# A change to a kernel

A Trainium2 kernel in raw Bass. Each change is traced through the code before it is run; then its result is given, and at the end why.

## The inputs

From the reference program:

~~~python
D_MODEL = 1024
BATCH = 1
SEQ = 256
DEPTH = 1
DEC_BATCH = 8
DEC_SEQ = 1
PAST_LEN = 1024
PAGE_SIZE = 128
HEAD_DIM = 64
A_HEADS = 8
A_WIDTH = A_HEADS * HEAD_DIM
A_DECAY_RANK = 64
A_ICLR_RANK = 64
A_GATE_RANK = 128
A_GN_EPS = 64e-5
B_HEADS = 8
B_KV_HEADS = 2
B_GROUP = B_HEADS // B_KV_HEADS
B_WIDTH = B_HEADS * HEAD_DIM
KV_WIDTH = B_KV_HEADS * HEAD_DIM
CMP_BLOCK = 32
CMP_HIDDEN = 128
SEL_BLOCK = 64
SEL_RATIO = SEL_BLOCK // CMP_BLOCK
TOP_N = 16
WINDOW = 512
Q_BLOCK = 128
FORCE_SCORE = 1e4
N_BUCKETS = 32
MAX_EXACT = N_BUCKETS // 2
MAX_DISTANCE = 1024
N_EXPERTS = 32
TOP_K = 4
D_FF = 1024
SWIGLU_ALPHA = 1.702
SWIGLU_LIMIT = 7.0
MOE_CHUNK = 128
NORM_EPS = 1e-6
NEG_INF = -1e30
A_COLS = (A_WIDTH, A_WIDTH, A_WIDTH, A_DECAY_RANK, A_ICLR_RANK, A_GATE_RANK)
A_PROJ = 3 * A_WIDTH + A_DECAY_RANK + A_ICLR_RANK + A_GATE_RANK
B_PROJ = B_WIDTH + 6 * KV_WIDTH + 3 * B_HEADS
GATE_PROJ = 2 * D_MODEL
MIX_COLS = (A_PROJ, B_PROJ, GATE_PROJ)
~~~

The reference program's inputs, by name, type and shape:

~~~text
x_prompt: float32 [1, 256, 1024]
x_sample: float32 [8, 1, 1024]
cache_cmp_kv: float32 [1, 80, 128, 2, 2, 64]
cache_sel_kv: float32 [1, 80, 128, 2, 2, 64]
state_win_kv: float32 [1, 8, 512, 2, 2, 64]
state_rwkv: float32 [1, 8, 8, 64, 64]
state_rwkv_shift: float32 [1, 8, 1792]
page_table: int32 [8, 8]
norm_attn: float32 [1, 1024]
w_in: float32 [1, 1024, 5144]
mu_shift: float32 [1, 1792]
w0: float32 [1, 512]
w_decay_up: float32 [1, 64, 512]
a0: float32 [1, 512]
w_iclr_up: float32 [1, 64, 512]
w_gate_up: float32 [1, 128, 512]
k_k: float32 [1, 512]
k_a: float32 [1, 512]
r_k: float32 [1, 8, 64]
ln_x_w: float32 [1, 512]
ln_x_b: float32 [1, 512]
pe_cmp_k: float32 [1, 32, 64]
pe_cmp_v: float32 [1, 32, 64]
w_cmp_k1: float32 [1, 2048, 128]
w_cmp_k2: float32 [1, 128, 64]
w_cmp_v1: float32 [1, 2048, 128]
w_cmp_v2: float32 [1, 128, 64]
rel_bias: float32 [32, 8]
w_br_a: float32 [1, 512, 1024]
w_br_b: float32 [1, 512, 1024]
w_out: float32 [1, 1024, 1024]
norm_ffn: float32 [1, 1024]
w_router: float32 [1, 1024, 32]
b_router: float32 [1, 32]
w_up: float32 [1, 32, 1024, 2048]
b_up: float32 [1, 32, 2048]
w_down: float32 [1, 32, 1024, 1024]
b_down: float32 [1, 32, 1024]
norm_final: float32 [1024]
~~~

## The kernel

This version passes the check below. Parts that the changes do not touch are left out, as marked.

~~~python
import math
from contextlib import ExitStack
import numpy as np
import concourse.bass as bass
from concourse import mybir
F32 = mybir.dt.float32
BF16 = mybir.dt.bfloat16
I32 = mybir.dt.int32
U32 = mybir.dt.uint32
ALU = mybir.AluOpType
ACT = mybir.ActivationFunctionType
AX = mybir.AxisListType.X
P = 128
D = 1024
KD = D // P
TP, TS = 256, 8
T = TP + TS
TILES = [(0, P), (P, P), (TP, TS)]
HD = 64
AP_COLS = 1792
NA_T = AP_COLS // P
# ... lines 22 to 43 left out
def shape_constants():
# ... lines 45 to 67 left out
    one_b[0:TS] = used.T & (np.arange(TS)[:, None] == (i // 32 + 4 * (i // 8 % 2))[None, :])
# ... lines 69 to 78 left out
def build(nc, a, o, scratch):
    ctx = ExitStack()
    with ctx:
# ... lines 82 to 106 left out
        psum = ctx.enter_context(nc.psum_tensor("bank", [P, 8, 512], F32))
        banks = [psum[:, i, :] for i in range(8)]
        masks = sb(ctx, "masks", [P, 3 * P + 11 * CH])
        ident, mean_m, ones_m = (masks[:, P * j:P * j + P] for j in range(3))
# ... lines 111 to 114 left out
        after = P
# ... lines 116 to 176 left out
        def cmp_weights(sp, dst, late, done, paced=False):
# ... lines 178 to 183 left out
        def filled(bank, n):
            for _ in range(n):
                nc.tensor.matmul(bank[:, 0:2 * P], ident, masks[:, 0:2 * P], start=True, stop=True)
# ... lines 187 to 189 left out
        def rwkv():
# ... lines 191 to 205 left out
            with ExitStack() as st:
                ps = sb(st, "shifted", [P, NA_T, T])
# ... lines 208 to 218 left out
        def project(ps, ar, q, wc, av, br, vt, ktt, r, k, v):
            with nc.Block() as block, ExitStack() as st:
# ... lines 221 to 229 left out
                omm, mp = sb(st, "one_minus_mu", [P, NA_T]), sb(st, "prev_times_mu", [P, NA_T, TS])
                wsm = sb(st, "sample_decay", [P, 4, TS])
                flat = lambda z: z[:].rearrange("p a b c -> p (a b c)")
                shift_rows = flat(av)[0:TS, 0:AP_COLS]
                shift_out = flat(br)[0:9, 0:AP_COLS]
                small_rows = pT[0:TS, 0:12, :].rearrange("p a b -> p (a b)")[:, 0:6 * 512].rearrange("p (a b) -> p a b", a=6)
                sqk = ar[:, 1]
                groups = [[12, 13], *([j, j + 1] for j in (4, 6, 0, 2, 8, 10, 18, 20, 22, 14, 16)), [GT]]
                tiles = [j for ts in groups for j in ts]
                group_of = {j: g for g, ts in enumerate(groups) for j in ts}
                c_of = lambda j: P * j
                n_of = lambda j: 24 if j == GT else P
                aux = (0, 1, 6, 7)
                x_in = [sem(f"x_in{t}") for t in range(3)]
                const_in, prm_in, prm2_in, sh_in, lw_in, ca_in = (sem(z) for z in ("const_in", "prm_in", "prm2_in", "rw_shift_in", "rw_w_in", "carry_in"))
                w_in = [sem(f"w_in{i}") for i in range(3)]
                sq, root = sem("squares"), sem("roots")
                prmT, pv, hTp, hT_ok = sem("prm_turned"), sem("prev_turned"), sem("h_turned"), sem("h_ready")
                proj, evict = sem("proj_done"), sem("proj_evicted")
                ps_ok, lin, lora, lev = Signal("lora_shift_done"), sem("lora_in_ready"), sem("lora_done"), sem("lora_evicted")
                sq_ok, kkn = sem("kk_squares_ready"), sem("kk_sum_done")
                pre, exps, pv_read = Signal("cum_ready"), sem("exps_done"), Signal("prev_read")
                kvp, kv_ok, shp, sh_ok = sem("kv_turned"), sem("kv_ready"), sem("shift_turned"), sem("shift_ready")
                sh_out = sem("shift_stored")
                smr, smp, sm_ok, sm_st = Signal("sample_ready"), sem("sample_turned"), sem("sample_rows_ready"), sem("sample_stored")
                tin, tokp, tk_a, tk_d = Signal("tok_inputs_ready"), sem("tok_turned"), sem("tok_ready_act"), sem("tok_ready_dve")
                kks = sem("kk_sums_read")
                pages, cols8 = sb(st, "pages", [P, 2], I32), sb(st, "cols8", [P, 8])
# ... lines 258 to 264 stand in the diff
                id_in, ag_in, diag_ok, sc_done, sc_ok = (sem("norm_" + n) for n in ("ident_in", "gain_in", "diag_ready", "scale_done", "scale_ready"))
                set_ok, hA_d, hA_a = sem("norm_consts_set"), sem("raw_h_dve"), sem("raw_h_act")
# ... lines 267 to 275 stand in the diff
                            sp.dma_start(masks[:, P:], a["c_masks"][:, P:]).then_inc(const_in, 16)
                        if g >= 3:
                            sp.wait_ge(proj, sum(len(ts2) for ts2 in groups[:g - 2]))
                        sp.dma_start(w[:, g % 3, :, 0:n],
                                     a["w_in"][0][:, c_of(ts[0]):c_of(ts[0]) + n].rearrange("(k p) n -> p k n", p=P)).then_inc(w_in[g % 3], 16)
                    for t in range(2):
                        sp.dma_start(pages[:, t:t + 1],
                                     bass.AP(a["page_table"].tensor, 32 * t, [[1, 32], [0, 4], [1, 1]])).then_inc(pg_in, 16)
                    sp.dma_start(cols8[:], a["c_cols"][:, 4:12]).then_inc(pg_in, 16)
                    sp.wait_ge(kv_ok, 6)
                    for b, name in enumerate(("cmp", "sel", "win")):
                        for t in range(2):
                            sp.dma_start(o[name + "_p"][0, 0, P * t:P * t + P].rearrange("t a g d -> t (a g d)"),
                                         kvtok[:, t, 256 * b:256 * b + 256]).then_inc(outs.sem, 16)
                        dst = o["win_s"][0, :, 511] if name == "win" else o[name + "_s"][0, :, 0]
                        sp.dma_start(dst.rearrange("t a g d -> t (a g d)"),
                                     kvtok[0:TS, 2, 256 * b:256 * b + 256]).then_inc(outs.sem, 16)
                    outs.n += 16 * 9
                    sp.wait_ge(sm_ok, 6)
                    sp.dma_start(scratch["rwkv_in"].rearrange("c b n -> b c n"), small_rows).then_inc(sm_st, 16)
                    sp.wait_ge(sm_st, 16)
                @block.gpsimd
                def _(pool):
# ... lines 299 to 303 left out
                    for kc in range(KD):
                        if kc == 0:
                            pool.wait_ge(sc_ok, 1)
                            pool.wait_ge(hA_d, 1 + KD // 2)
                            pool.wait_ge(hA_a, KD // 2)
                        nc.gpsimd.tensor_tensor(hT[:, kc, :], hA[:, kc, :], scale[:], ALU.mult).then_inc(hT_ok, 1)
# ... lines 310 to 314 left out
                def _(act):
                    act.dma_start(attn_gain[:], a["norm_attn"][0].rearrange("(k p) -> p k", p=P), allow_slow_non_contiguous=True).then_inc(ag_in, 16)
                    for name, n in (("ln_x_w", 4), ("ln_x_b", 4), ("norm_ffn", 8), ("pe_cmp_k", 16), ("pe_cmp_v", 16)):
                        src = a[name][0].flatten() if len(a[name].shape) > 2 else a[name][0]
                        act.dma_start(rows[PRM[name]:PRM[name] + n, :], src.rearrange("(r c) -> r c", c=P)).then_inc(prm2_in, 16)
                    act.dma_start(wd[0:64, :], a["w_decay_up"][0]).then_inc(lw_in, 16)
                    act.dma_start(wd[64:P, :], a["w_iclr_up"][0]).then_inc(lw_in, 16)
                    act.dma_start(wg, a["w_gate_up"][0]).then_inc(lw_in, 16)
                    act.wait_ge(one_ok, 1)
                    nc.scalar.activation(one[:], one[:], ACT.Sqrt)
                    def squares(i, t):
                        n = TILES[t][1]
                        sq_tmp = flat(br)[:, 0:D] if i % 2 == 0 else flat(br)[:, D:2 * D]
                        act.wait_ge(x_in[t], 16)
                        if i == 2:
                            act.wait_ge(sq, 1)
                        nc.scalar.activation(sq_tmp[0:n], x[0:n, t, :], ACT.Square, accum_out=ss[0:n, t:t + 1]).then_inc(sq, 1)
                    def rooted(i, t):
                        n = TILES[t][1]
                        act.wait_ge(sq, i + 1)
                        nc.scalar.activation(ss[0:n, t:t + 1], ss[0:n, t:t + 1], ACT.Sqrt, bias=eps[0:n, 0:1], scale=1.0 / D).then_inc(root, 1)
# ... lines 336 to 342 stand in the diff
                    rooted(0, 2)
                    squares(2, 1)
                    rooted(1, 0)
                    rooted(2, 1)
                    def evicted(lo, hi):
                        for i in range(lo, hi):
                            j = tiles[i]
                            n = n_of(j)
                            act.wait_ge(proj, i + 1)
                            nc.scalar.activation(tile_of(j)[0:n], banks[2 + i % 4][0:n, 0:T], ACT.Copy).then_inc(evict, 1)
                    def lora_out(i):
                        m = i % 4
                        act.wait_ge(lora, i + 1)
                        src = banks[aux[i % 4]][:, 0:T]
                        if i < 4:
                            ins = nc.scalar.activation(sig[:, m, :], src, ACT.Sigmoid, bias=col("w0", m))
                        elif i < 8:
                            ins = nc.scalar.activation(ia[:, m, :], src, ACT.Sigmoid, bias=col("a0", m))
                        else:
                            ins = nc.scalar.activation(q["gate"][:, m, :], src, ACT.Copy)
                        ins.then_inc(lev, 1)
                    act.wait_ge(ps_ok.sem, 2)
                    nc.scalar.activation(act_in[0:64, 0, :], ps[0:64, 12, :], ACT.Tanh).then_inc(lin, 1)
                    nc.scalar.activation(act_in[64:P, 0, :], ps[64:P, 12, :], ACT.Copy).then_inc(lin, 1)
                    nc.scalar.activation(act_in[:, 1, :], ps[:, 13, :], ACT.Sigmoid).then_inc(lin, 1)
                    act.wait_ge(evict, RAW)
                    evicted(RAW, 6)
# ... lines 370 to 377 left out
                        nc.scalar.activation(sqk[:, m, :], banks[aux[m]][:, 0:T], ACT.Sqrt).then_inc(kks, 1)
                    evicted(14, 17)
                    act.wait_ge(pre.sem, 1)
                    decay = math.exp(-0.5)
                    nc.scalar.activation(ar[:, 1, :, 0:TP], cum[:, :, 0:TP], ACT.Exp, scale=-decay).then_inc(exps, 1)
                    nc.scalar.activation(q["bt"][:, :, 0:TP], cum[:, :, 0:TP], ACT.Exp, scale=decay).then_inc(exps, 1)
                    nc.scalar.activation(ar[:, 0, :, 0:TP], ar[:, 0, :, 0:TP], ACT.Exp, scale=-decay).then_inc(exps, 1)
                    nc.scalar.activation(wsm[:], sig[:, :, TP:T], ACT.Exp, scale=-decay).then_inc(exps, 1)
                    evicted(17, 25)
                    for i, dst in enumerate((vt, av[:, :, 0, :], br[:, :, 0, :], ktt)):
                        act.wait_ge(tokp, 2 * i + 2)
                        if i == 2:
                            act.wait_ge(sh_out, 32)
                        nc.scalar.activation(dst[:, 8:16, :], banks[aux[(2 * i + 1) % 4]].rearrange("p (c f) -> p c f", f=HD), ACT.Copy).then_inc(tk_a, 1)
                @block.vector
                def _(dve):
                    step = stepper(dve, dve_chain)
                    tt_, ts_, stt = nc.vector.tensor_tensor, nc.vector.tensor_scalar, nc.vector.scalar_tensor_tensor
                    nc.vector.memset(one[:], 1.0).then_inc(one_ok, 1)
                    nc.vector.memset(ss[:], 0.0).then_inc(set_ok, 1)
# ... lines 398 to 409 stand in the diff
                        step(nc.vector.reciprocal(ss[0:n, t:t + 1], ss[0:n, t:t + 1]))
                        ts_(diag[0:n, t0:t0 + n], ident[0:n, 0:n], ss[0:n, t:t + 1], None, ALU.mult).then_inc(diag_ok, 1)
                    dve.wait_ge(sc_done, 1)
                    nc.vector.tensor_copy(scale[:], banks[1][:, 0:T]).then_inc(sc_ok, 1)
                    dve.wait_ge(sc_ok, 1)
                    def evicted_raw(lo, hi):
                        for i in range(lo, hi):
                            dve.wait_ge(proj, i + 1)
                            tt_(tile_of(tiles[i]), banks[2 + i % 4][:, 0:T], scale[:], ALU.mult).then_inc(evict, 1)
                    evicted_raw(0, 2)
                    dve.wait_ge(prmT, 1)
                    nc.vector.tensor_copy(prm[:], banks[6][:, 0:NPRM]).then_inc(prm_ok, 1)
                    dve.wait_ge(prm_ok, 1)
                    mu = prm[:, PRM["mu_shift"]:PRM["mu_shift"] + NA_T]
                    step(ts_(omm[:], mu, -1.0, 1.0, ALU.mult, ALU.add))
                    dve.wait_ge(pv, 1)
                    step(tt_(mp[:], banks[7][:, 0:NA_T * TS].rearrange("p (a b) -> p a b", b=TS),
                             mu[:, :, None].to_broadcast([P, NA_T, TS]), ALU.mult), pv_read)
                    def shifted(i):
                        j = tiles[i]
# ... lines 430 to 436 left out
                    evicted_raw(2, RAW)
# ... lines 438 to 466 left out
                    wcb = wc[:][:, :, :, None].to_broadcast([P, 4, 4, CH])
                    step(tt_(by_chunk(sig), by_chunk(q["bt"]), wcb, ALU.mult))
                    step(tt_(by_chunk(ia), by_chunk(q["kt"]), wcb, ALU.mult), tin)
                    for i in range(4):
                        dve.wait_ge(shp, i + 1)
                        n = min(512, AP_COLS - 512 * i)
                        nc.vector.tensor_copy(shift_out[:, 512 * i:512 * i + n], banks[aux[i]][0:9, 0:n]).then_inc(sh_ok, 1)
                    for i in range(6):
                        dve.wait_ge(kvp, i + 1)
                        n = TILES[i // 2][1]
                        nc.vector.tensor_copy(kvtok[0:n, i // 2, 384 * (i % 2):384 * (i % 2) + 384], banks[aux[i % 4]][0:n, 0:384]).then_inc(kv_ok, 1)
                    dve.wait_ge(pg_in, 48)
                    for p in range(8):
                        ts_(C["idx"][:, p, :], pages[:], 32.0, cols8[:, p:p + 1], ALU.mult, ALU.add).then_inc(C["idx_ok"], 1)
                    for i in range(6):
                        dve.wait_ge(smp, i + 1)
                        nc.vector.tensor_copy(small_rows[:, i, :], banks[aux[i % 4]][0:TS, :]).then_inc(sm_ok, 1)
                    for i, dst in enumerate((vt, av[:, :, 0, :], br[:, :, 0, :], ktt)):
                        dve.wait_ge(tokp, 2 * i + 1)
                        if i == 2:
                            dve.wait_ge(sh_out, 32)
                        nc.vector.tensor_copy(dst[:, 0:8, :], banks[aux[(2 * i) % 4]].rearrange("p (c f) -> p c f", f=HD)).then_inc(tk_d, 1)
                @block.tensor
# ... lines 490 to 509 stand in the diff
                            mm = mmul(banks[1][:, t0:t0 + n], all_ones[0:n, :], diag[0:n, t0:t0 + n], start=True, stop=True)
                        mm.then_inc(sc_done, 1)
                    def turned_rows():
                        pe.wait_ge(prm_in, 16 * 7)
                        pe.wait_ge(prm2_in, 16 * 5)
                        nc.tensor.transpose(banks[6][:, 0:NPRM], rows[:, :], ident[0:NPRM, 0:NPRM]).then_inc(prmT, 1)
                        pe.wait_ge(sh_in, 16)
                        for j in range(NA_T):
                            mm = nc.tensor.transpose(banks[7][:, TS * j:TS * j + TS], shift_rows[:, P * j:P * j + P], ident[0:TS, 0:TS])
                        mm.then_inc(pv, 1)
                    def projected(lo, hi):
                        for i in range(lo, hi):
                            j = tiles[i]
                            g = group_of[j]
                            c, n = c_of(j) - c_of(groups[g][0]), n_of(j)
                            if j == groups[g][0]:
                                pe.wait_ge(w_in[g % 3], 16 * (g // 3 + 1))
                            if i >= 4:
                                pe.wait_ge(evict, i - 3)
# ... lines 529 to 534 stand in the diff
                        cs = slice(P * (i % 4), P * (i % 4) + P)
                        if i >= 4:
                            pe.wait_ge(lev, i - 3)
                        lh, rh = ((wd[0:64, cs], act_in[0:64, 0]), (wd[64:P, cs], act_in[64:P, 0]), (wg[:, cs], act_in[:, 1]))[i // 4]
                        mmul(banks[aux[i % 4]][:, 0:T], lh, rh, start=True, stop=True).then_inc(lora, 1)
                    projected(0, 2)
                    token_scale()
                    turned_rows()
                    projected(2, 6)
                    pe.wait_ge(const_in, 16)
                    pe.wait_ge(lin, 3)
                    pe.wait_ge(lw_in, 48)
                    pe.wait_ge(pv_read.sem, 1)
                    for i in range(8):
                        lora_up(i)
                    projected(6, 10)
                    for i in range(8, 12):
                        lora_up(i)
                    projected(10, 14)
                    pe.wait_ge(lev, 12)
                    for m in range(4):
# ... lines 556 to 559 left out
                    for i in range(4):
                        for j in range(min(4, NA_T - 4 * i)):
                            mm = nc.tensor.transpose(banks[aux[i]][0:9, P * j:P * j + P], pT[:, 4 * i + j, TP - 1:T], ident)
                        mm.then_inc(shp, 1)
                    projected(20, 25)
                    for i in range(6):
# ... lines 566 to 570 left out
                        for j in range(3):
                            mm = nc.tensor.transpose(banks[aux[i % 4]][0:n, P * j:P * j + P], tile_of(KVT + 3 * (i % 2) + j)[:, t0:t0 + n], ident)
                        mm.then_inc(kvp, 1)
                    pe.wait_ge(smr.sem, 1)
                    for i, src in enumerate((wsm[:], kk[:, :, TP:T], cum[:, :, TP:T], q["k2"][:, :, TP:T], v[:, :, TP:T], r[:, :, TP:T])):
# ... lines 576 to 581 left out
                        for m in range(4):
                            mm = nc.tensor.transpose(banks[aux[i % 4]][0:TS, P * m:P * m + P], src[:, m, :], ident)
                        mm.then_inc(smp, 1)
                    pe.wait_ge(tin.sem, 1)
                    for i, src in enumerate((v, ar[:, 0], sig, ia)):
                        for tt in range(2):
# ... lines 588 to 591 left out
                            for b in range(8):
                                c, m = 2 * tt + b // 4, b % 4
                                for gs in halves_of:
                                    mm = mmul(banks[aux[(2 * i + tt) % 4]][gs, HD * b:HD * b + HD], src[gs, m, CH * c:CH * c + CH], ident[gs, gs],
                                              start=True, stop=True)
                            mm.then_inc(tokp, 1)
        def rwkv_chunks(ar, q, bk, wc, av, br, vt, ktt, r, v):
            with nc.Block() as block, ExitStack() as st:
# ... lines 600 to 607 left out
                n, half = TS * 8, HD // 2
# ... lines 609 to 641 left out
                def _(act):
                    copy = lambda dst, src: nc.scalar.activation(dst, src, ACT.Copy)
# ... lines 644 to 662 left out
                def _(pool):
# ... lines 664 to 667 left out
                    for tt in range(2):
                        bs = slice(8 * tt, 8 * tt + 8)
                        wide = lambda mk: mk[:, None, :].to_broadcast([P, 8, HD])
# ... lines 671 to 673 left out
                    for c in range(1, 4):
                        step(tt_(Dg[:, 4 * c:4 * c + 4], id_m[:, None, :].to_broadcast([P, 4, HD]),
                                 wc[:, :, c:c + 1].to_broadcast([P, 4, HD]), ALU.mult), dg_ok)
                @block.vector
                def _(dve):
                    step = stepper(dve, dve_chain)
                    tt_, ts_, stt = nc.vector.tensor_tensor, nc.vector.tensor_scalar, nc.vector.scalar_tensor_tensor
                    wide = lambda mk: mk[:, None, :].to_broadcast([P, 8, HD])
# ... lines 682 to 737 left out
                def _(pe):
# ... lines 739 to 852 left out
                    for m in range(4):
                        for gs in halves_of:
                            mm = mmul(banks[0][gs, HD * m:HD * m + HD], NS[gs, 12 + m, :], ident[gs, gs], start=True, stop=True)
# ... lines 856 to 860 left out
        def attend():
            with ExitStack() as st:
# ... lines 863 to 865 left out
                sc_ = {"Q": spare[:, 0:TS * 32].rearrange("p (b h) -> p b h", b=TS), "bias": spare[:, 256:256 + PAST + 1],
# ... lines 867 to 880 left out
        def compress(sel, rows, qg, hot, B0, B1, gtok, bin_):
            with nc.Block() as block, ExitStack() as st:
# ... lines 883 to 890 left out
                ys = spare[0:TS, NF + 4 * T:NF + 4 * T + 512]
                sS, vec, val, sa, ysm, s_in, wkv_out = (C[z] for z in ("sS", "vec", "val", "sa", "ysm", "s_in", "wkv_out"))
                n_h, half = TS * 8, HD // 2
# ... lines 894 to 909 left out
                extra_ok, pe_ok, gl_ok, kc, vc = sem("prompt_pairs_ready"), sem("pe_bias_ready"), sem("hidden_ready"), sem("kc_done"), sem("vc_done")
# ... lines 911 to 956 left out
                def _(act):
                    copy = lambda dst, src: nc.scalar.activation(dst, src, ACT.Copy)
                    for kv in range(2):
                        copy(extra[:, kv, :, 0:NCB], tile_of(KVT + kv)[:, 0:TP].rearrange("p (n r) -> p r n", n=NCB)).then_inc(extra_ok, 1)
                    for b in range(NR // 2):
# ... lines 962 to 969 left out
                        for i in (i for i, at in enumerate(at_half) if at // 2 == b and i in on_act):
                            act.wait_ge(setd, i + 1)
                            if i < 7:
                                nc.scalar.activation(qg[:, i - 3, :], banks[3][:, 0:T], ACT.Copy, scale=SCALE).then_inc(set_a, 1)
                            elif i == 8:
                                copy(y[:, :, TP:T], banks[3][:, 0:4 * TS].rearrange("p (m t) -> p m t", m=4)).then_inc(set_a, 1)
# ... lines 976 to 991 left out
                def _(dve):
# ... lines 993 to 995 left out
                    def sample_half(task):
                        hs = slice(16 * (task // 8), 16 * (task // 8) + 16)
                        keys = lambda z: z[:, None, :].to_broadcast([P, 16, HD])
                        vals = lambda z: z[:, hs][:, :, None].to_broadcast([P, 16, HD])
# ... lines 1000 to 1062 left out
                    dve.wait_ge(kc, 1)
# ... lines 1064 to 1068 left out
                def _(pe):
# ... lines 1070 to 1079 left out
                    def setup(i):
# ... lines 1081 to 1088 left out
                        elif i < 7:
                            for g in range(2):
                                h = 4 * g + i - 3
                                mm = mmul(banks[3][HD * g:HD * g + HD, 0:T], ident[:, HD * (h % 2):HD * (h % 2) + HD], qT[:, h // 2, :],
                                          start=True, stop=True)
                        elif i == 7:
                            for t, (t0, n) in enumerate(TILES):
                                mm = nc.tensor.transpose(banks[3][0:n, 32 * t:32 * t + 24], tile_of(GT)[0:24, t0:t0 + n], ident[0:24, 0:24])
                        elif i == 8:
                            pe.wait_ge(sy_in, 16)
                            for m in range(4):
                                mm = nc.tensor.transpose(banks[3][:, TS * m:TS * m + TS], ys[:, P * m:P * m + P], ident[0:TS, 0:TS])
# ... lines 1101 to 1106 left out
                    for b in range(NR // 2):
                        if b % 2 == 0:
                            pe.wait_ge(C["raw_in"][b // 2], 32)
                        for r in (2 * b, 2 * b + 1):
                            if r >= 3:
                                pe.wait_ge((fl_a, fl_d)[(r - 3) % 2], 2 * ((r - 3) // 2) + 1)
                            for kv in range(2):
                                for t in range(2):
                                    c0 = 256 * (r % 4) + P * kv
                                    mm = nc.tensor.transpose(banks[r % 3][:, TP * kv + P * t:TP * kv + P * t + P], raw[b // 2][:, t, c0:c0 + P], ident)
# ... lines 1117 to 1132 left out
                    mm.then_inc(kc, 1)
# ... lines 1134 to 1139 left out
        def attend_prompt(sel, rows, qg, B0, B1, gtok, sc_, sel_in, bin_):
            with nc.Block() as block, ExitStack() as st:
# ... lines 1142 to 1186 left out
                def _(act):
                    def gate(t):
                        act.wait_ge(mtd, t + 1)
                        nc.scalar.activation(gT[:, t, :], gate_bank(t)[:, 0:T], ACT.Tanh, scale=0.5).then_inc(mte, 1)
# ... lines 1191 to 1196 left out
                    def turned(i):
# ... lines 1198 to 1201 left out
                        nc.scalar.activation(pTs[:, i % 4, 0:2 * nk], banks[2 + i % 2][:, 0:2 * nk], ACT.Copy).then_inc(te, 1)
# ... lines 1203 to 1218 left out
                def _(dve):
# ... lines 1220 to 1230 left out
                    seen = lambda j: cseen[:, j].rearrange("p t n -> p (t n)")[:, None, :].to_broadcast([P, 8, 16])
                    pcu = pc[:].rearrange("p a b c d -> p (a b c) d")
                    bcu = lambda z: z[:][:, :, None].to_broadcast([P, 16, NCB])
# ... lines 1234 to 1247 left out
                    def scores(i):
                        h, tt = units[i]
                        nk = P * (tt + 1)
                        bias = (B0, B1)[tt][:, h, ::-1][:, None, :].to_broadcast([P, 2, nk])
# ... lines 1252 to 1283 left out
                def _(pe):
# ... lines 1285 to 1291 left out
                    def gate(t, lo, hi):
# ... lines 1293 to 1296 left out
                        for kc in range(lo, hi):
                            mm = mmul(gate_bank(t)[:, 0:T], w[:, t // 2 % 2, kc, P * (t % 2):P * (t % 2) + P], C["hT"][:, kc, :], start=(kc == 0), stop=(kc == KD - 1))
# ... lines 1299 to 1303 left out
                    for j in range(4):
                        if j >= 2:
                            pe.wait_ge(cpe, j - 1)
                        for u in range(4):
                            i = 4 * j + u
                            g, r, tt = i // 8, i % 8 // 2, i % 2
                            mm = nc.tensor.transpose(banks[6 + j % 2][0:NCB, P * u:P * u + P], pc[:, g, r, tt, :], ident)
# ... lines 1311 to 1321 left out
                    def turn(i):
# ... lines 1323 to 1326 left out
                        for br in range(2):
                            for kt in range(tt + 1):
                                c = P * ((tt + 1) * br + kt)
                                mm = nc.tensor.transpose(banks[2 + i % 2][:, c:c + P], s_sb[:, i % 4, br, P * kt:P * kt + P], ident)
# ... lines 1331 to 1361 left out
        def attend_samples(sel, qg, B1, sc_, sel_in, br_in):
            with nc.Block() as block, ExitStack() as st:
# ... lines 1364 to 1375 left out
                group, jg, hmask, one_b = const[:, 0:P], const[:, P:P + 4], const[:, P + 4:P + 12], const[0:TS, P + 46:2 * P + 46]
# ... lines 1377 to 1410 left out
                def _(act):
                    copy = lambda dst, src: nc.scalar.activation(dst, src, ACT.Copy)
# ... lines 1413 to 1431 left out
                def _(dve):
# ... lines 1433 to 1438 left out
                    tt_(gates8[:], banks[0][:, 2 * P:2 * P + 24].rearrange("p (h c) -> p c h", c=3), hmask[:, None, :].to_broadcast([P, 3, 8]),
# ... lines 1440 to 1442 left out
                    for u in range(0, 20, 2):
# ... lines 1444 to 1451 left out
                        if u == 8:
# ... lines 1453 to 1455 left out
                            nc.vector.tensor_copy(sc4[:], sc[:][:, None, :].to_broadcast([P, 4, 32])).then_inc(cp_ok, 1)
# ... lines 1457 to 1467 left out
                    for c in range(2):
# ... lines 1469 to 1472 left out
                        step(tt_(blocks, blocks, pick[:, 8 * c:8 * c + 8][:, None, :, None].to_broadcast([P, 4, 8, 16]), ALU.add))
# ... lines 1474 to 1494 left out
                    step(tt_(coef[:, 3, :].rearrange("p (a b) -> p a b", a=2), own[:][:, :, None].to_broadcast([P, 2, 2]),
                             gates8[:, 0, 0:2][:, None, :].to_broadcast([P, 2, 2]), ALU.mult))
                    by_d = lambda z: z[:, :, None].to_broadcast([P, 4, HD])
# ... lines 1498 to 1503 left out
                def _(pe):
                    mmul = nc.tensor.matmul
                    pe.wait_ge(c_in, 32)
                    mmul(banks[0][:, 0:2 * P].rearrange("p (i c) -> p i c", i=2), one_b, kvtok[0:TS, 2, 256:768].rearrange("p (i a c) -> p i a c", i=2, a=2)[:, :, 1, :],
                         start=True, stop=True)
                    mmul(banks[0][:, 2 * P:2 * P + 24], one_b, sc_["gtok"][0:TS, 2, :], start=True, stop=True).then_inc(own_d, 1)
# ... lines 1510 to 1520 left out
                    def turn(gi):
                        j, c = groups[gi]
                        for k in range(4):
# ... lines 1524 to 1534 left out
                            for i in range(4):
                                src = win[b][:, i, 0:P] if c == 2 else sel[:, b, c, i, 0:P]
                                mm = nc.tensor.transpose(banks[4 + k][:, P * i:P * i + P], src, ident)
# ... lines 1538 to 1548 left out
                    for gi in range(6):
# ... lines 1550 to 1554 left out
                        if gi == 3:
                            pe.wait_ge(cp_ok, 1)
                            mmul(banks[3][:, 128:160], group, sc[:], start=True, stop=True)
                            nc.tensor.transpose(banks[3][:, 2 * P:3 * P], sc4[:].rearrange("p a b -> p (a b)"), ident).then_inc(impd, 1)
# ... lines 1559 to 1562 left out
                    for i in range(8):
                        mm = nc.tensor.transpose(banks[4 + i // 4][:, P * (i % 4):P * (i % 4) + P], ss[:, P * i:P * i + P], ident)
# ... lines 1565 to 1570 left out
                    for i in range(4):
                        mm = nc.tensor.transpose(banks[6][:, P * i:P * i + P], sw[:, P * i:P * i + P], ident)
# ... lines 1573 to 1587 left out
                    for g, gs in enumerate(halves_of):
                        mm = mmul(banks[3 + g][gs, 0:P], y[:], ident, start=True, stop=True)
                    mm.then_inc(yt, 1)
        def merge(sel, br_in):
            with nc.Block() as block, ExitStack() as st:
# ... lines 1593 to 1607 left out
                def _(sp):
# ... lines 1609 to 1611 left out
                    for t, (t0, n) in enumerate(TILES):
                        src = a["x_prompt"][0, t0:t0 + n, :] if t < 2 else a["x_sample"][:, 0, :]
# ... lines 1614 to 1637 left out
                def _(act):
                    nc.scalar.activation(root_w[:], ident[:, 0:1], ACT.Sqrt)
                    for m in range(KD):
                        act.wait_ge(od, m + 1)
                        nc.scalar.activation(xT[:, m, :], banks[m % 2][:, 0:T], ACT.Copy, scale=0.5).then_inc(oe, 1)
                    act.wait_ge(partd, 1)
                    nc.scalar.activation(part[:, 0, :], banks[2][:, 0:T], ACT.Copy).then_inc(part_a, 1)
                @block.vector
                def _(dve):
                    step = stepper(dve, dve_chain)
                    tt_, stt = nc.vector.tensor_tensor, nc.vector.scalar_tensor_tensor
                    nc.vector.tensor_scalar(twice, ident, 2.0, None, ALU.mult).then_inc(twice_ok, 1)
                    nc.vector.memset(fold[:, NEXP:2 * NEXP], 1.0 / (NEXP * D))
                    for g in range(4):
                        gs = slice(NEXP * g, NEXP * g + NEXP)
                        nc.vector.tensor_copy(fold[gs, 0:NEXP], ident[gs, gs])
# ... lines 1654 to 1660 left out
                    tt_(wr[:], wr[:], prm[:, PRM["norm_ffn"]:PRM["norm_ffn"] + KD].unsqueeze(2).to_broadcast([P, KD, NEXP]), ALU.mult).then_inc(wr_ok, 1)
# ... lines 1662 to 1705 left out
        B, S = {}, {}
        def expert_buffers():
# ... lines 1708 to 1721 left out
            for n in ("up_used", "down_used", "x_in", "x_turned", "xT_ready", "up_done", "g_ready", "sig_ready", "h_ready",
                      "h_turned", "hT_ready", "down_done", "y_ready", "tw_read", "back_ready", "comb", "added", "u_read", "idx", "pick_up", "pick_down", "rows_stored", "table_read", "routes_done", "ninth_in"):
                S[n] = sem("ex_" + n)
        def route(st):
# ... lines 1726 to 1760 left out
            def act_routes(act):
                act.wait_ge(ms, 2)
                nc.scalar.activation(ss[:], ss[:], ACT.Sqrt).then_inc(root, 1)
                nc.scalar.activation(warm[:], ident[:, 0:1], ACT.Exp)
                def rows_out(i):
                    t, n, cols = i // 2, TILES[i // 2][1], slice(512 * (i % 2), 512 * (i % 2) + 512)
                    act.wait_ge(td, i + 1)
                    nc.scalar.activation(x[0:n, t, cols], row_banks[i][0:n, :], ACT.Copy).then_inc(te, 1)
                    if i == 0:
                        act.wait_ge(rst_ok, 1)
                    nc.scalar.activation(h[0:n, t, cols], row_banks[i][0:n, :], ACT.Copy, scale=ss[0:n, t:t + 1]).then_inc(h_ok, 1)
# ... lines 1772 to 1782 left out
                nc.scalar.activation(B["x0"], banks[4], ACT.Copy).then_inc(first_ok, 1)
            def dve_routes(dve):
# ... lines 1785 to 1793 left out
                ts_(ss[0:TS, 2:3], means(2, 3, TS), NORM_EPS, None, ALU.add).then_inc(ms, 1)
# ... lines 1795 to 1802 left out
                tt_(top_d[:], top[:, :, 0:TOPK], top[:, :, 0:1].to_broadcast([P, 3, TOPK]), ALU.subtract).then_inc(mxr, 1)
                step(nc.vector.tensor_copy(topf[:], topi[:]))
                step(tt_(oh[:], num[:, 0:NEXP].unsqueeze(1).unsqueeze(1).to_broadcast([P, 3, TOPK, NEXP]), topf[:, :, 0:TOPK].unsqueeze(3).to_broadcast([P, 3, TOPK, NEXP]), ALU.is_equal))
                red(asg[:], oh[:].rearrange("p t k e -> p t e k"), axis=AX).then_inc(asg_ok, 1)
                step(tt_(cell[:, :, :, 0, 0:NEXP], oh[:], dest[:, :, :, 0].unsqueeze(3).to_broadcast([P, 3, TOPK, NEXP]), ALU.mult))
# ... lines 1808 to 1810 left out
                step(tt_(top_w[:], top_w[:], tsum[:].unsqueeze(2).to_broadcast([P, 3, TOPK]), ALU.mult))
                step(tt_(cell[:, :, :, 1, 0:NEXP], oh[:], top_w[:].unsqueeze(3).to_broadcast([P, 3, TOPK, NEXP]), ALU.mult))
                dve.wait_ge(rkd, 1)
                step(nc.vector.tensor_copy(rank[:, 0:2, :].rearrange("p a b -> p (a b)"), banks[5][:, 0:64]))
                step(nc.vector.tensor_copy(rank[0:TS, 2, :], banks[5][0:TS, 64:96]))
                for t in range(3):
                    ts_(own[:, t, :], num[:, P:P + SLOTS], rank[:, t, 0:1], asg[:, t, 0:1], ALU.is_equal, ALU.mult).then_inc(own_ok, 1)
                step(tt_(ohr[:], oh[:], rank[:].unsqueeze(2).to_broadcast([P, 3, TOPK, NEXP]), ALU.mult))
                step(red(rki[:], ohr[:], axis=AX))
                dve.wait_ge(td, 6)
                for t in range(3):
                    tt_(hit[:, t], num[:, P:2 * P].unsqueeze(1).to_broadcast([P, TOPK, P]), rki[:, t].unsqueeze(2).to_broadcast([P, TOPK, P]),
                        ALU.is_equal).then_inc(cell_ok, 1)
                dve.wait_ge(bias_in, 96)
                nc.vector.tensor_copy(B["pick_up"][:], B["pick"][:, 0:1].to_broadcast([2 * NEXP, SLOTS])).then_inc(S["pick_up"], 1)
                nc.vector.tensor_copy(B["pick_down"][:], B["pick"][:, 0:1].to_broadcast([2 * NEXP, SLOTS])).then_inc(S["pick_down"], 1)
# ... lines 1827 to 1842 left out
                step(tt_(wl[:], upto[:].unsqueeze(1).to_broadcast([1, MORE, NEXP]),
                         num[0:1, 0:MORE].unsqueeze(2).to_broadcast([1, MORE, NEXP]), ALU.is_le))
# ... lines 1845 to 1848 left out
            def gains(bank):
                for g in range(2):
                    gs = slice(SLOTS * g, SLOTS * g + SLOTS)
                    ins = nc.vector.tensor_tensor(B["xT"][:, :, gs], bank.rearrange("p (k s) -> p k s", k=4)[:, :, gs],
                                                  R["gcol"][:, 2 * g:2 * g + 2].rearrange("p q c -> p (q c)").unsqueeze(2).to_broadcast([P, 4, SLOTS]), ALU.mult)
# ... lines 1854 to 1861 left out
            def dve_routes_more(dve):
# ... lines 1863 to 1865 left out
                step(tt_(ohr[:], oh[:], base[:].unsqueeze(1).unsqueeze(1).to_broadcast([P, 3, TOPK, NEXP]), ALU.mult))
# ... lines 1867 to 1874 left out
                last = lambda ap, n: ap.unsqueeze(3).to_broadcast([P, 3, TOPK, n])
                step(tt_(xeq[:], num[:, 0:MORE].unsqueeze(1).unsqueeze(1).to_broadcast([P, 3, TOPK, MORE]), last(ocol[:], MORE), ALU.is_equal))
                for j in range(2):
                    step(tt_(more_cell[:, :, :, j, :], xeq[:], last(top_w[:] if j else dest[:, :, :, 0], MORE), ALU.mult))
                for t in range(3):
                    tt_(hit[:, t], num[:, P:2 * P].unsqueeze(1).to_broadcast([P, TOPK, P]), slot[:, t].unsqueeze(2).to_broadcast([P, TOPK, P]),
# ... lines 1881 to 1897 left out
            def pe_routes(pe):
# ... lines 1899 to 1905 left out
                for i in range(6):
# ... lines 1907 to 1909 left out
                    for j in range(4):
                        mm = nc.tensor.transpose(row_banks[i][0:n, P * j:P * j + P], xT[:, 4 * (i % 2) + j, t0:t0 + n], ident)
# ... lines 1912 to 1936 left out
                for k in range(4):
                    mm = nc.tensor.transpose(banks[4][:, P * k:P * k + P], B["x0"][:, 256 * (k // 2):256 * (k // 2) + 256].rearrange("s (p c) -> s c p", c=2)[:, k % 2, :], ident)
# ... lines 1939 to 1948 left out
        def expert_tiles(B, S, st, sp_routes, pool_routes, act_routes, dve_routes, pe_routes, gains, dve_routes_more, pool_routes_more, pe_routes_more):
# ... lines 1950 to 1954 left out
            names = ("w", "x_in", "x_turned", "xT", "up", "g", "lin", "sig", "l", "h", "h_turned", "hT", "down", "y_ready", "comb", "idx", "pick", "tw", "back", "added")
            w_in, x_in, x_turned, xT_ready, up_done, g_ready, lin_ready, sig_ready, l_ok, h_ready, h_turned, hT_ready, \
# ... lines 1957 to 1960 left out
            gained = slot_of(15)[0:TS, 0:D]
# ... lines 1962 to 1981 left out
            with nc.Block() as block:
# ... lines 1983 to 2036 left out
                def _(pool):
                    step = stepper(pool, pool_chain)
                    last_row = pool.to_reg(2 * T - 1)
                    def gather(e, n, wait):
                        if wait:
                            pool.wait_ge(S["x_in"], 16 * (e - 1))
# ... lines 2043 to 2047 left out
                        pool.indirect_dma_start(B["xg"][:], None, halves(scratch["h"]), bass.IndirectOffsetOnAxis(ap=B["si"][:, 0:1], axis=0),
                                                bounds_check=last_row, oob_is_err=False).then_inc(S["x_in"], 16)
# ... lines 2050 to 2055 left out
                    def further(c, e, first):
# ... lines 2057 to 2061 left out
                        pool.indirect_dma_start(B["xg"][:], None, halves(scratch["h"]), bass.IndirectOffsetOnAxis(ap=B["si"][:, 0:1], axis=0),
                                                bounds_check=last_row, oob_is_err=False).then_inc(x_in, 16)
                        pool.wait_ge(x_in, 16 * (c + 1))
                    def sample_gained(again):
                        summed(pool, again, 0)
                        nc.gpsimd.tensor_tensor(gained, x[0:TS, 2, :], gain[0:TS, :], ALU.mult).then_inc(z_ok, 1)
# ... lines 2068 to 2073 left out
                def _(act):
                    act_routes(act)
                    def turned_h(e):
                        act.wait_ge(S["h_turned"], e + 1)
                        nc.scalar.activation(B["hT"][:].rearrange("p a b -> p (a b)"), banks[7][:], ACT.Copy).then_inc(S["hT_ready"], 1)
                    def sigmoid(e):
                        act.wait_ge(S["g_ready"], e + 1)
                        nc.scalar.activation(B["sig"][:], B["g"][:], ACT.Sigmoid, scale=1.702).then_inc(S["sig_ready"], 1)
                    def rows(e, wait):
# ... lines 2083 to 2085 left out
                        nc.scalar.activation(B["y"][:], banks[4][:], ACT.Copy).then_inc(S["y_ready"], 1)
# ... lines 2087 to 2102 left out
                    nc.scalar.activation(root_in[:], ident[:, 0:1], ACT.Sqrt)
                    rows(NEXP - 1, True)
                    copy = lambda dst, bank: nc.scalar.activation(dst, bank[:], ACT.Copy)
                    def further(c, e, first):
                        act.wait_ge(g_ready, c + 1)
                        nc.scalar.activation(B["sig"][:], B["g"][:], ACT.Sigmoid, scale=1.702).then_inc(sig_ready, 1)
# ... lines 2109 to 2112 left out
                    def norm(again):
                        for i, t in enumerate(norm_order):
# ... lines 2115 to 2118 left out
                            nc.scalar.activation(ss[0:n, again, t:t + 1], ss[0:n, again, t:t + 1], ACT.Sqrt, bias=eps[0:n, 0:1], scale=1.0 / D).then_inc(root, 1)
                        act.wait_ge(z_ok, again + 1)
                        act.wait_ge(s_ok, again + 1)
                        nc.scalar.activation(y_out[2][0:TS], gained, ACT.Copy, scale=ss[0:TS, again, 2:3]).then_inc(y_ok[2], 1)
# ... lines 2123 to 2128 left out
                def _(dve):
# ... lines 2130 to 2146 left out
                    def pick_upper(e):
                        nc.vector.tensor_copy(B["pick_up"][:], B["pick"][:, bass.ds(e, 1)].to_broadcast([2 * NEXP, SLOTS])).then_inc(S["pick_up"], 1)
                    def pick_lower(e):
                        dve.wait_ge(S["down_done"], e)
                        nc.vector.tensor_copy(B["pick_down"][:], B["pick"][:, bass.ds(e, 1)].to_broadcast([2 * NEXP, SLOTS])).then_inc(S["pick_down"], 1)
# ... lines 2152 to 2197 left out
                    def norm(again):
                        for i, t in enumerate(norm_order):
                            n, scale = TILES[t][1], ss[0:TILES[t][1], again, t:t + 1]
                            dve.wait_ge(root, 3 * again + i + 1)
                            if t == 2:
                                nc.vector.reciprocal(scale, scale).then_inc(s_ok, 1)
                            else:
                                step(nc.vector.reciprocal(scale, scale))
                                nc.vector.scalar_tensor_tensor(y_out[t][0:n], x[0:n, t, :], scale, gain[0:n, :], ALU.mult, ALU.mult).then_inc(y_ok[t], 1)
# ... lines 2207 to 2210 left out
                    def further(c, e, first):
                        if not first:
                            dve.wait_ge(down_done, c)
                        nc.vector.tensor_copy(B["pick_up"][:], B["pick"][:, bass.ds(e, 1)].to_broadcast([2 * NEXP, SLOTS])).then_inc(pick_ok, 1)
                        dve.wait_ge(x_turned, c + 1)
                        for k in range(2):
                            ks = slice(SLOTS * k, SLOTS * k + SLOTS)
                            mul = nc.vector.tensor_tensor(B["xT"][:, :, ks], banks[6].rearrange("p (k s) -> p k s", k=4)[:, :, ks],
                                                          prm[:, PRM["norm_ffn"] + 4 * k:PRM["norm_ffn"] + 4 * k + 4].unsqueeze(2).to_broadcast([P, 4, SLOTS]), ALU.mult)
# ... lines 2220 to 2240 left out
                def _(pe):
                    mmul = nc.tensor.matmul
                    def turn_x(e, back=False):
                        pe.wait_ge(S["x_in"], 16 * e)
                        if back:
                            pe.wait_ge(S["added"], 6 * (e - 2))
                        for k in range(4):
                            mm = nc.tensor.transpose(banks[6][:, P * k:P * k + P], B["xg"][:, 256 * (k // 2):256 * (k // 2) + 256].rearrange("s (p c) -> s c p", c=2)[:, k % 2, :], ident)
                        mm.then_inc(S["x_turned"], 1)
                    def turn_h(e):
                        pe.wait_ge(S["h_ready"], e + 1)
                        for k in range(4):
                            mm = nc.tensor.transpose(banks[7][:, P * k:P * k + P], B["h"][:].rearrange("s (p c) -> s c p", c=4)[:, k, :], ident)
# ... lines 2254 to 2351 left out
                    def further(c, e, first):
                        if not first:
                            pe.wait_ge(added, 6 * c)
                        pe.wait_ge(x_in, 16 * (c + 1))
                        for k in range(4):
                            mm = nc.tensor.transpose(banks[6][:, P * k:P * k + P], B["xg"][:, P * k:P * k + P], ident)
# ... lines 2358 to 2369 left out
                        for k in range(4):
                            mm = nc.tensor.transpose(banks[7][:, P * k:P * k + P], B["h"][:, P * k:P * k + P], ident)
# ... lines 2372 to 2396 left out
SCRATCH = [("rwkv_in", (6, TS, 512), F32), ("rwkv_out", (TS, 512), F32),
           ("bias", (8, NX), F32), ("h", (T, D), F32)]
INS = ['x_prompt', 'x_sample', 'cache_cmp_kv', 'cache_sel_kv', 'state_win_kv', 'state_rwkv', 'state_rwkv_shift', 'page_table',
# ... lines 2400 to 2402 left out
OUTS = [('y_p', (1, TP, D)), ('y_s', (TS, 1, D)), ('cmp_p', (1, 1, TP, 2, 2, HD)), ('sel_p', (1, 1, TP, 2, 2, HD)),
        ('win_p', (1, 1, TP, 2, 2, HD)), ('wkv_p', (1, 1, 8, HD, HD)), ('shift_p', (1, 1, AP_COLS)),
        ('cmp_s', (1, TS, 1, 2, 2, HD)), ('sel_s', (1, TS, 1, 2, 2, HD)), ('win_s', (1, TS, 512, 2, 2, HD)),
        ('wkv_s', (1, TS, 8, HD, HD)), ('shift_s', (1, TS, AP_COLS))]
# ... lines 2407 to 2422 left out
~~~

## The check

Each version is built for the chip and then run in the instruction-level simulator with its race detector on. The run must end, and the outputs must be finite and agree with the reference within bounds. A version can fail by a data race, a semaphore race, a deadlock, NaN or inf, wrong values, a read of memory that it has not written, or a refusal by the build. The simulator fills memory that was never written with NaN and refuses most reads of bytes that still belong to an earlier tile. The race detector takes semaphore waits and drains, with what follows from them, as order. Queue order serves between TensorE's matmuls and transposes, except in the row-tile case below; on another engine it does not order a compute instruction's write after an earlier compute instruction's read, whatever the distance. It also counts as data races, when nothing orders them, two engines on one PSUM bank and 32-partition quadrant, reads included; two matmuls from different row tiles of one tiling mode into one bank and quadrant; and two Pool instructions in which different Q7 cores both read or both write the same 16 partitions, the cores being counted from each operand's start partition. A wait on an engine's compute instruction covers its earlier compute instructions. Most reads of SBUF or PSUM bytes last written under another tensor's name are refused, padding included.

## Change 1, to the kernel above

~~~diff
--- before.py
+++ after.py
@@ -258,7 +258,7 @@
                 pg_in = sem("pages_in")
                 prm_ok, hs_turned = sem("prm_ready"), sem("h_samples_turned")
                 one, one_ok = sb(st, "one", [1, 1]), sem("one_set")
-                RAW = 4
+                RAW, turn_bank = 4, (0, 1, 3, 6)
                 hA = kvtok[:].rearrange("p a b -> p (a b)")[:, 0:KD * T].rearrange("p (k t) -> p k t", k=KD)
                 attn_gain, eps, all_ones = sb(st, "attn_gain", [P, KD]), sb(st, "norm_eps", [P, 1]), sb(st, "all_ones", [P, P])
                 diag, scale = sb(st, "scale_diag", [P, T]), sb(st, "token_scale", [P, T])
@@ -267,9 +267,9 @@
                 @block.sync
                 def _(sp):
                     sp.dma_start(masks[:, 0:P], a["c_masks"][:, 0:P]).then_inc(id_in, 16)
+                    sp.dma_start(x[0:TS, 2, :], a["x_sample"][:, 0, :]).then_inc(x_in[2], 16)
                     sp.dma_start(x[:, 0, :], a["x_prompt"][0, 0:P, :]).then_inc(x_in[0], 16)
                     sp.dma_start(x[:, 1, :], a["x_prompt"][0, P:TP, :]).then_inc(x_in[1], 16)
-                    sp.dma_start(x[0:TS, 2, :], a["x_sample"][:, 0, :]).then_inc(x_in[2], 16)
                     for g, ts in enumerate(groups):
                         n = sum(n_of(j) for j in ts)
                         if g == 1:
@@ -336,7 +336,7 @@
                     act.wait_ge(ag_in, 16)
                     for kc in range(1, KD, 2):
                         act.wait_ge(hTp, kc + 1)
-                        nc.scalar.activation(hA[:, kc, 0:TP], banks[kc % 4][:, 0:TP], ACT.Copy, scale=attn_gain[:, kc:kc + 1]).then_inc(hA_a, 1)
+                        nc.scalar.activation(hA[:, kc, 0:TP], banks[turn_bank[kc % 4]][:, 0:TP], ACT.Copy, scale=attn_gain[:, kc:kc + 1]).then_inc(hA_a, 1)
                     act.wait_ge(set_ok, 3)
                     squares(0, 2)
                     squares(1, 0)
@@ -398,12 +398,12 @@
                     nc.vector.memset(eps[:], NORM_EPS).then_inc(set_ok, 1)
                     nc.vector.memset(all_ones[:], 1.0).then_inc(set_ok, 1)
                     dve.wait_ge(ag_in, 16)
-                    for kc in range(0, KD, 2):
-                        dve.wait_ge(hTp, kc + 1)
-                        nc.vector.tensor_scalar(hA[:, kc, 0:TP], banks[kc % 4][:, 0:TP], attn_gain[:, kc:kc + 1], None, ALU.mult).then_inc(hA_d, 1)
                     dve.wait_ge(hs_turned, 1)
                     tt_(hA[:, :, TP:T], banks[7][:, NA_T * TS:(NA_T + KD) * TS].rearrange("p (k t) -> p k t", t=TS),
                         attn_gain[:].unsqueeze(2).to_broadcast([P, KD, TS]), ALU.mult).then_inc(hA_d, 1)
+                    for kc in range(0, KD, 2):
+                        dve.wait_ge(hTp, kc + 1)
+                        nc.vector.tensor_scalar(hA[:, kc, 0:TP], banks[turn_bank[kc % 4]][:, 0:TP], attn_gain[:, kc:kc + 1], None, ALU.mult).then_inc(hA_d, 1)
                     for i, t in enumerate((2, 0, 1)):
                         t0, n = TILES[t]
                         dve.wait_ge(root, i + 1)
@@ -490,20 +490,20 @@
                 def _(pe):
                     mmul = nc.tensor.matmul
                     pe.wait_ge(id_in, 16)
-                    for t in range(2):
-                        pe.wait_ge(x_in[t], 16)
-                    for kc in range(KD):
-                        if kc >= 4:
-                            pe.wait_ge(hA_a if kc % 2 else hA_d, kc // 2 - 1)
-                        for t in range(2):
-                            mm = nc.tensor.transpose(banks[kc % 4][:, P * t:P * t + P], x[:, t, P * kc:P * kc + P], ident)
-                        mm.then_inc(hTp, 1)
                     pe.wait_ge(x_in[2], 16)
                     for kc in range(KD):
                         mm = nc.tensor.transpose(banks[7][:, TS * (NA_T + kc):TS * (NA_T + kc) + TS], x[0:TS, 2, P * kc:P * kc + P], ident[0:TS, 0:TS])
                     mm.then_inc(hs_turned, 1)
-                    pe.wait_ge(hA_d, KD // 2 + 1)
-                    pe.wait_ge(hA_a, KD // 2)
+                    for t in range(2):
+                        pe.wait_ge(x_in[t], 16)
+                    def raw_ready(kc):
+                        pe.wait_ge(*((hA_a, kc // 2 + 1) if kc % 2 else (hA_d, kc // 2 + 2)))
+                    for kc in range(KD):
+                        if kc >= 4:
+                            raw_ready(kc - 4)
+                        for t in range(2):
+                            mm = nc.tensor.transpose(banks[turn_bank[kc % 4]][:, P * t:P * t + P], x[:, t, P * kc:P * kc + P], ident)
+                        mm.then_inc(hTp, 1)
                     def token_scale():
                         pe.wait_ge(diag_ok, 3)
                         for t0, n in TILES:
@@ -529,6 +529,8 @@
                             if i == RAW:
                                 pe.wait_ge(hT_ok, KD)
                             for kc in range(KD):
+                                if i == 0:
+                                    raw_ready(kc)
                                 mm = mmul(banks[2 + i % 4][0:n, 0:T], w[:, g % 3, kc, c:c + n], (hA if i < RAW else hT)[:, kc, :], start=(kc == 0), stop=(kc == KD - 1))
                             mm.then_inc(proj, 1)
                     def lora_up(i):
~~~

### Trace

1. The diff, in order.
   - `RAW, turn_bank = 4, (0, 1, 3, 6)`: a new tuple of PSUM bank numbers.
   - SP: the `x[0:TS, 2, :]` load with `x_in[2]` moves ahead of the two prompt loads.
   - ACT: the odd-`kc` copies read `banks[turn_bank[kc % 4]]` instead of `banks[kc % 4]`.
   - DVE: the sample product (bank 7 into `hA[:, :, TP:T]`, `hA_d`) moves ahead of the even-`kc` products, which use the new banks.
   - PE: sample transposes into bank 7 come first. Prompt transposes use the new banks and wait through `raw_ready(kc - 4)`. The two full waits on `hA_d` and `hA_a` are gone.
   - PE `projected`: at `i == 0`, `raw_ready(kc)` stands before each matmul.

2. Bank mapping. For kc = 0..7 the banks are 0, 1, 3, 6, 0, 1, 3, 6. Even kc means banks 0 and 3, read by DVE; odd kc means banks 1 and 6, read by ACT. The writer and both readers use the same index expression, so each reader takes the bank that PE filled. Both column ranges are 0:256, 1 KiB of a 2 KiB bank. DVE and ACT never share one of these banks, and bank 7 is read here by DVE alone.

3. New count on `hA_d`. The sample product makes it 1; kc 0, 2, 4, 6 make it 2, 3, 4, 5. `hA_a` becomes 1, 2, 3, 4 for kc 1, 3, 5, 7. `raw_ready(kc)` waits `hA_d >= kc // 2 + 2` for even kc: 2, 3, 4, 5. For odd kc it waits `hA_a >= kc // 2 + 1`: 1, 2, 3, 4. These are exactly the values that the matching product posts. Each semaphore has one engine incrementing it, in that engine's FIFO order, so no wait can be met by a foreign increment.

4. Are the transposes safe when a bank is reused? kc=4 calls `raw_ready(0)`, `hA_d >= 2`: DVE has read bank 0. kc=5 needs `hA_a >= 1`: bank 1 read. kc=6 needs `hA_d >= 3`: bank 3 read at kc=2. kc=7 needs `hA_a >= 2`: bank 6 read at kc=3. Had the old expression `kc // 2 - 1` stayed with the sample first, kc=4 would have waited for 1 only; the new offset accounts for the shift.

5. Does the first projection collide with a bank still being read? The bank is `banks[2 + i % 4]`: 2, 3, 4, 5 for i = 0..3. At i=0 the matmuls write bank 2 while DVE may still read banks 0 or 3 and ACT banks 1 or 6. Bank 2 is not in `turn_bank`, so nothing reads it. Under the former mapping bank 2 held a turned tile, and this overlap would have been a collision by the Trainium skill's PSUM page, which counts any two engines on one bank and quadrant.

6. At i=1 the matmul writes bank 3, last read by DVE at kc=6. Before the last i=0 matmuls, `raw_ready(6)` waited `hA_d >= 5` and `raw_ready(7)` waited `hA_a >= 4`. PE is in order, so i=1 follows both waits. The bank is free, and `start=True` at kc=0 clears its bits before accumulating.

7. Are the matmul operands complete? At i=0, kc=0, the operand is `hA[:, 0, :]`, 264 columns. Columns 0:256 come from the kc=0 product (value 2), columns 256:264 from the sample product (value 1). The wait for 2 covers both. At kc=1, `hA_a >= 1` covers the prompt part, and the earlier `hA_d` wait covers the samples for every kc. At kc=7, value 4 and the same apply. For i=1..3 there is no wait, but all eight were taken during i=0. `projected(0, 2)` is the first call after the transposes, so nothing skips i=0. The matmul reads of one kc and the DVE or ACT writes of a later kc are disjoint slices.

8. The removed waits also protected other banks. `token_scale()` writes bank 1, last read by ACT at kc=5; it runs after `projected(0, 2)`, past `hA_a >= 4`. `turned_rows()` writes bank 6, last read by ACT at kc=7, closed by the same value. It writes bank 7 columns 0:112, whose earlier DVE read posted `hA_d` 1, below the 5 waited for. DVE's later read of bank 7 waits `pv`, and of bank 6 waits `prmT`.

9. Sample transposes. PE waits `id_in` and `x_in[2] >= 16`, then writes bank 7 columns 8*(14+kc), from 112 to 176. `hs_turned` rides on the last one, and matmuls complete in program order. The DVE slice is `NA_T * TS` = 112 to 22*8 = 176, the same range. While DVE reads it, PE writes only 0, 1, 3, 6, 2. All sample transposes use 8 partitions starting at 0, one row tile.

10. SP order. Each x tile has its own semaphore, and `squares(0, 2)` waits `x_in[2]`, so the swapped issue changes no meaning. The three destinations are disjoint.

11. Is there a cycle? DVE waits `ag_in`, then `hs_turned`, which PE posts needing only DMAs. PE kc 0..3 need no product. DVE kc=0 needs `hTp >= 1`, ACT kc=1 needs 2; both release kc 4 and 5, and so on to kc 7 with `hTp` 8. i=0 then needs 5 and 4, which follow. ACT's squares come after its copies and need `set_ok` 3, posted before DVE's loops. DVE's `root` waits need ACT only; `sc_done` needs PE past i=1, where no `evict` wait applies because i < 4. The chain is acyclic.

12. Pool. It waits `hA_d >= 1 + KD // 2` = 5 and `hA_a >= 4`, totals that remain unchanged by the reorder, before reading all of `hA`. The product order inside DVE does not matter at the full count. `attn_gain` is still covered by `ag_in` on both readers. Lines 299-303 are not printed, but Pool cannot touch PSUM, so they cannot use banks 3 or 6.

13. Weighing. The riskiest new access is the i=0 accumulation starting while other engines still drain turned banks, followed by bank 3 at i=1. It is closed by bank 2 being outside `turn_bank` and by `raw_ready(6)` with `hA_d >= 5`. Counts, operands and freed banks all agree. The forecast is that the version passes.

Verdict before the run: it passes the check (chance of passing: 96 in 100).

### Result

The version passed the check. It also gave the right result on a Trainium2 chip.

## Why change 1 passed

A near version failed with a data race:

~~~text
PsumBankConflict: PSUM bank conflict (core 0): DVE READ(bank) and the earlier PE WRITE(bank) both use PSUM bank 2, partitions 0-31, and nothing orders them: the earlier instruction is PE instruction #29 and engine DVE is only synchronized with PE instructions through #22.
Prior Instruction I-567 :  PE Matmult wait:S[raw_h_dve]>=4 out=[dt.float32@bank_set+1024:[[4096, 128], [1, 264]]] in=[dt.float32@kvtok_set+1056:[[2304, 128], [1, 264]], dt.float32@w_group_set+1024:[[6144, 128], [1, 128]]] start_tensor_calc=False stop_tensor_calc=False tile_size=(128, 128) tile_position=(0, 0) 
[cut]
~~~

From that version to this one:

~~~diff
--- before.py
+++ after.py
@@ -259,5 +259,5 @@
                 prm_ok, hs_turned = sem("prm_ready"), sem("h_samples_turned")
                 one, one_ok = sb(st, "one", [1, 1]), sem("one_set")
-                RAW = 4
+                RAW, turn_bank = 4, (0, 1, 3, 6)
                 hA = kvtok[:].rearrange("p a b -> p (a b)")[:, 0:KD * T].rearrange("p (k t) -> p k t", k=KD)
                 attn_gain, eps, all_ones = sb(st, "attn_gain", [P, KD]), sb(st, "norm_eps", [P, 1]), sb(st, "all_ones", [P, P])
@@ -337,5 +337,5 @@
                     for kc in range(1, KD, 2):
                         act.wait_ge(hTp, kc + 1)
-                        nc.scalar.activation(hA[:, kc, 0:TP], banks[kc % 4][:, 0:TP], ACT.Copy, scale=attn_gain[:, kc:kc + 1]).then_inc(hA_a, 1)
+                        nc.scalar.activation(hA[:, kc, 0:TP], banks[turn_bank[kc % 4]][:, 0:TP], ACT.Copy, scale=attn_gain[:, kc:kc + 1]).then_inc(hA_a, 1)
                     act.wait_ge(set_ok, 3)
                     squares(0, 2)
@@ -404,5 +404,5 @@
                     for kc in range(0, KD, 2):
                         dve.wait_ge(hTp, kc + 1)
-                        nc.vector.tensor_scalar(hA[:, kc, 0:TP], banks[kc % 4][:, 0:TP], attn_gain[:, kc:kc + 1], None, ALU.mult).then_inc(hA_d, 1)
+                        nc.vector.tensor_scalar(hA[:, kc, 0:TP], banks[turn_bank[kc % 4]][:, 0:TP], attn_gain[:, kc:kc + 1], None, ALU.mult).then_inc(hA_d, 1)
                     for i, t in enumerate((2, 0, 1)):
                         t0, n = TILES[t]
@@ -503,5 +503,5 @@
                             raw_ready(kc - 4)
                         for t in range(2):
-                            mm = nc.tensor.transpose(banks[kc % 4][:, P * t:P * t + P], x[:, t, P * kc:P * kc + P], ident)
+                            mm = nc.tensor.transpose(banks[turn_bank[kc % 4]][:, P * t:P * t + P], x[:, t, P * kc:P * kc + P], ident)
                         mm.then_inc(hTp, 1)
                     def token_scale():
~~~

The riskiest place is `projected(0, 2)`. At `i == 0` it now starts after `raw_ready(0)`, while DVE and ACT still read turned tiles. It writes `banks[2 + i % 4]`, bank 2. `turn_bank = 4, (0, 1, 3, 6)` keeps bank 2 out of the turned set, so no reader is there.

The near version turned tiles into `banks[kc % 4]`. Its message names a matmul into `bank_set+1024`, bank 2 at 512 floats a bank, with `kvtok_set+1056`, which is 4 × 264: i=0, kc=4, after `raw_h_dve` >= 4. That value covers DVE's product for kc=4, not kc=6, which also reads bank 2. The counts fit: 8 sample and 14 prompt transposes reach #22, the last for kc=6, and the fifth matmul is #29. The reader is therefore very likely DVE's kc=6 product.

The per-`kc` waits order the `hA` data but not the bank. The rule is stated by the message and by the Trainium skill's PSUM page: two engines on one bank and quadrant need an order, reads included. Bank 3, written at i=1, is safe because `raw_ready(6)` waits for `hA_d` 5, DVE's kc=6 read of it.

The trace in hindsight. The forecast was right. Step 5 decided it: bank 2 lies outside `turn_bank`, and it predicted the near version's collision. Step 6 closed bank 3 with `hA_d >= 5`. One slip, without effect, in step 9: while DVE reads the samples, "PE writes only 0, 1, 3, 6, 2". Bank 2 cannot be among them, since its first matmul follows `raw_ready(0)`, `hA_d >= 2`, and the sample read posts 1. The recounted values in steps 3, 4, 7 and 8 hold. Step 12 touches left-out Pool lines and says so; the pass settles that doubt for the simulator, and the reported chip run gave the right result.

To carry over. When a full wait before a matmul is split into waits per operand slice, check separately that the matmul's output bank is not one that another engine still reads for a later slice.
